# A change to a kernel

A Trainium2 kernel in raw Bass. Each change is traced through the code before it is run; then its result is given, and at the end why.

## The inputs

From the reference program:

~~~python
D_MODEL = 1024
BATCH = 1
SEQ = 1024
DEPTH = 2
N_A = DEPTH // 2
N_B = DEPTH - N_A
RET_HEADS = 4
RET_QK_DIM = D_MODEL // RET_HEADS
RET_V_DIM = 2 * D_MODEL // RET_HEADS
RET_CHUNK = 128
ROPE_BASE = 10000.0
RET_IN_WIDTH = 2 * RET_HEADS * RET_QK_DIM + 2 * RET_HEADS * RET_V_DIM
FOX_HEADS = 16
FOX_HEAD_DIM = D_MODEL // FOX_HEADS
Q_BLOCK = 128
FORGET_BIAS_CENTER = 2.0
D_FF = 4 * D_MODEL
EPS = 1e-6
MAX_POS_OFFSET = 4096
kernel_name = "yoco_retention_forgetting_attention_adaln"
_drawn_inputs = setup_inputs
def setup_inputs(seed: int = 0) -> dict:
    key = jax.random.key(seed)
    ks = jax.random.split(key, 24)
    f32 = jnp.float32
    D = D_MODEL
    def w(k, shape, fan_in, s=1.0):
        return jax.random.normal(k, shape, f32) * (s * fan_in ** -0.5)
    def gain(k, shape):
        return 1.0 + 0.02 * jax.random.normal(k, shape, f32)
    x = jax.random.normal(ks[0], (BATCH, SEQ, D), f32)
    c = jax.random.normal(ks[1], (BATCH, D), f32)
    offset = jax.random.randint(ks[2], (BATCH, 1), 0, MAX_POS_OFFSET, dtype=jnp.int32)
    positions = offset + jnp.arange(SEQ, dtype=jnp.int32)[None, :]
    return {
        "x": x,
        "c": c,
        "positions": positions,
        "norm_mix_gain": gain(ks[3], (DEPTH, D)),
        "norm_mlp_gain": gain(ks[4], (DEPTH, D)),
        "w_ada": w(ks[5], (DEPTH, D, 6 * D), D, 0.5),
        "b_ada": 0.02 * jax.random.normal(ks[6], (DEPTH, 6 * D), f32),
        "w_mlp_in": w(ks[7], (DEPTH, D, D_FF), D),
        "w_mlp_out": w(ks[8], (DEPTH, D_FF, D), D_FF),
        "ret_w_in": w(ks[9], (N_A, D, RET_IN_WIDTH), D),
        "ret_norm_gain": gain(ks[10], (N_A, RET_HEADS, RET_V_DIM)),
        "ret_w_out": w(ks[11], (N_A, RET_HEADS * RET_V_DIM, D), RET_HEADS * RET_V_DIM),
        "kv_norm_gain": gain(ks[12], (D,)),
        "kv_w_ada": w(ks[13], (D, 2 * D), D, 0.5),
        "kv_b_ada": 0.02 * jax.random.normal(ks[14], (2 * D,), f32),
        "kv_w": w(ks[15], (D, 2 * D + FOX_HEADS), D),
        "forget_bias": FORGET_BIAS_CENTER + 0.1 * jax.random.normal(ks[16], (FOX_HEADS,), f32),
        "k_norm_gain": gain(ks[17], (FOX_HEAD_DIM,)),
        "fox_w_in": w(ks[18], (N_B, D, 2 * D), D),
        "q_norm_gain": gain(ks[19], (N_B, FOX_HEAD_DIM)),
        "fox_w_out": w(ks[20], (N_B, D, D), D),
    }
def setup_inputs(seed=0):
    import zlib
    import numpy as np
    out = dict(_drawn_inputs(seed))
    spreads = {}
    factors = {'norm_mix_gain': 7.494,
     'norm_mlp_gain': 4.746,
     'ret_norm_gain': 8.0,
     'kv_norm_gain': 31.413,
     'kv_b_ada': 8.0,
     'forget_bias': 8.0,
     'k_norm_gain': 32.922,
     'q_norm_gain': 32.906}
    for name, (base, spread) in spreads.items():
        noise = np.random.default_rng([zlib.crc32(name.encode()), seed]).standard_normal(out[name].shape)
        drawn = base * np.exp(spread * noise) if base else spread * noise
        out[name] = __import__('jax').numpy.asarray(drawn.astype(out[name].dtype))
    for name, factor in factors.items():
        out[name] = (out[name] * factor).astype(out[name].dtype)
    return out
~~~

## The kernel

This version passes the check below. Parts that the changes do not touch are left out, as marked.

~~~python
from contextlib import ExitStack
import numpy as np
import concourse.bass as bass
from concourse import mybir
ALU = mybir.AluOpType
ACT = mybir.ActivationFunctionType
AX = mybir.AxisListType
F32 = mybir.dt.float32
F32R = mybir.dt.float32r
BF16 = mybir.dt.bfloat16
I32 = mybir.dt.int32
P = 128
D = 1024
S = 1024
KT = D // P
HALF = 512
RET_HEADS = 4
RET_DK = D // RET_HEADS
# ... lines 19 to 41 left out
class Tally:
    def __init__(self, sem):
        self.sem, self.n, self.run = sem, 0, 0
    def add(self, ins):
# ... lines 46 to 57 left out
def build(nc, x, vec_a, vec_b, forget_bias, positions, w_ada, kv_w_ada, w_mlp_in, w_mlp_out, ret_w_in,
          ret_w_out, kv_w, fox_w_in, fox_w_out, ret_decay, out):
    with ExitStack() as ctx:
        def sem(name):
            return ctx.enter_context(nc.semaphore(name))
        def sb(name, shape, dt=F32):
            return ctx.enter_context(nc.sbuf_tensor(name, shape, dt))
        def region(nbytes, *layouts):
            base, sets = nc.sbuf_base, []
            for layout in layouts:
                with ExitStack() as scope:
                    sets.append([scope.enter_context(nc.sbuf_tensor(n, s, d)) for n, s, d in layout])
                    assert nc.sbuf_base - base <= nbytes + 64, (layout[0][0], nc.sbuf_base - base)
            sb(f"region_of_{layouts[0][0][0]}", [P, nbytes // 4])
# ... lines 72 to 78 stand in the diff
             ("rg", [P, VT, S], F32), ("rdec", [P, 388], F32), ("qdec", [P, 260], F32),
             ("rs", [P, 2, 384], F32), ("k_tok", [P, 2, HALF], F32), ("qd", [P, 2, 768], F32)],
            [("q1", [P, 3, S], F32R), ("k1", [P, 3, S], F32R), ("q2", [P, 3, S], F32R), ("k2", [P, 3, S], F32R),
# ... lines 82 to 91 stand in the diff
            [("z_hi", [P, 4, S], F32R), ("z_lo", [P, 4, S], F32R)],
            [("stage", [P, 6, S], F32), ("cosT", [P, S], F32), ("sinT", [P, S], F32)],
            [("under_stage", [P, 6, S], F32), ("wf", [P, KT, P], F32R)],
# ... lines 95 to 97 left out
            [("above_sq", [P, 4, S], F32), ("sq_low", [P, 2, S], F32R)])
        w_raw = sb("w_raw", [P, 2, 2048])
        w_hi = sb("w_hi", [P, 2, 2048], F32R)
# ... lines 101 to 107 stand in the diff
        one_col = sb("one_col", [P, 1])
        ident_b = sb("ident_b", [P, P], BF16)
        mask_b = sb("mask_b", [P, P], BF16)
        ada = sb("ada", [P, 112])
# ... lines 112 to 118 left out
        x_sums = sb("x_sums", [P, 8])
        f_bias = sb("f_bias", [FOX_HEADS, 1])
        chunk_decay = sb("chunk_decay", [P, 1])
        rstd = low_tiles[:, 0, :]
# ... lines 123 to 130 stand in the diff
        y_ret = misc[:, 0:2, :].rearrange("p a (b n) -> p (a b) n", n=HALF)
        y_sq = misc[:, 2, :].rearrange("p (b n) -> p b n", n=HALF)
        z_ret = misc[:, 3, :].rearrange("p (b n) -> p b n", n=HALF)
        rstd_ret = misc[:, 4, 0:HALF]
# ... lines 135 to 153 left out
        def half(hf):
            return slice(hf * HALF, (hf + 1) * HALF)
# ... lines 156 to 165 left out
        def scratch(name, shape):
            return nc.dram_tensor(name, shape, F32, kind="Internal").ap()
        qk_s = scratch("qk_s", (16, P, S))
        g_s = scratch("g_s", (16, P, S))
        v_s = scratch("v_s", (S, 2 * D))
        fk_hi_s, fk_lo_s = scratch("fk_hi_s", (8, P, S)), scratch("fk_lo_s", (8, P, S))
# ... lines 172 to 178 stand in the diff
        stage_dma = [sem(f"stage_dma{i}") for i in range(8)]
        w_loaded = [sem(f"w_loaded{i}") for i in range(2)]
        ada_first_loaded = [sem(f"ada_first_loaded{i}") for i in range(8)]
# ... lines 182 to 184 left out
        w_begun = sem("w_begun")
        a_full, a_free = sem("a_full"), sem("a_free")
# ... lines 187 to 199 left out
        z_ready, z_hi_done, z_lo_done = sem("z_ready"), sem("z_hi_done"), sem("z_lo_done")
# ... lines 201 to 219 left out
        s_full, s_read, max_split_done, max_loaded = (
            sem("s_full"), sem("s_read"), sem("max_split_done"), sem("max_loaded"))
        st_full, exp_done, pv_done = sem("st_full"), sem("exp_done"), sem("pv_done")
# ... lines 223 to 232 stand in the diff
        z_last_loaded = sem("z_last_loaded")
        C = 2 * P
        KT_BANK = (7, 4, 5)
        fox_blocks = [(hf, b, max(P * b, HALF * hf), HALF * (hf + 1) - max(P * b, HALF * hf))
# ... lines 237 to 268 left out
        xin = [stage[:, t, :] for t in range(6)] + [w_raw[:, 1, 0:S], low_tiles[:, 0, :]]
        squared = misc[:, 0:2, :]
        T_SLOT = 4
        ADA_PIECES = ((0, 2), (2, 4), (4, 5), (5, 6), (6, 7), (7, 8))
# ... lines 273 to 295 stand in the diff
            for e in pieces_of[n][:-1]:
                n_mid += 1
                mid_of[e] = n_mid
            for m in range(4):
                for at in ADDS[i]:
                    before = tile_adds.get((at, m), 0)
# ... lines 302 to 305 left out
        def ring_a(t, slot):
            if slot == RING_X:
                return xa_hi[:] if t is w_hi else xa_lo[:]
            return t[:, slot // 2, slot % 2 * S:slot % 2 * S + S]
        def ring_b(t, slot):
# ... lines 311 to 326 stand in the diff
                eng.wait_ge(o_full, layer * 4 * NP + 4 * n + 4)
            else:
                eng.wait_ge(piece_used, layer * N_MID + mid_of[e])
        block = ctx.enter_context(nc.Block())
        @block.sync
        def _(sp):
# ... lines 333 to 335 left out
            def load_pair(p, slot, src, first=False):
                if not first:
                    sp.wait_ge(lo_done, p - 1)
                dst = w_raw[:, slot, :].rearrange("p (k m) -> p k m", k=src.shape[1])
                sp.dma_start(dst, src).then_inc(w_loaded[slot], 16)
# ... lines 341 to 382 left out
            def mlp_loads(base, layer):
                with sp.Fori(0, 8) as s:
# ... lines 385 to 444 stand in the diff
            with sp.Fori(0, 2) as i:
                for j in range(2):
                    load_pair(i * 2 + (W_FK + j), j, in_pair(kv_w, i * 512 + 256 * j))
            with sp.Fori(0, 2) as i:
# ... lines 449 to 453 left out
            def save_max(h):
                sp.wait_ge(s_read, h * 9 + 9)
                for n in range(2):
                    row = fox_tiles(h)[2][68 + n:69 + n, :].bitcast(F32)
                    sp.dma_start(row, max_rows[8 * n:8 * n + 8, :]).then_inc(max_loaded, 16)
            for g in range(2):
                for j in range(2):
                    load_pair(g * 2 + (W_FOX + j), j, out_pair(fox_w_out, g * 512, j))
                for h in range(9) if g == 0 else range(9, FOX_HEADS):
                    if h == 0:
                        sp.wait_ge(h_part_free, 1)
                        for dst, src in head_parts(1)[:4]:
                            sp.dma_start(dst, src).then_inc(second_qk_loaded, 16)
                    save_max(h)
            mlp_loads(W_MLP1, 1)
            for t in range(8):
                if t in (5, 7):
                    sp.wait_ge(out_copied, t // 2 - 1)
                else:
                    sp.wait_ge(a_free, A_OUT + (t if t < 5 else 5) + 1)
# ... lines 474 to 476 left out
        def _(pool):
            pool.dma_start(misc[:, 3, :].bitcast(I32), positions.partition_broadcast(P)).then_inc(pos_loaded, 16)
# ... lines 479 to 506 left out
            def sum_squares(a):
                for hf in range(2):
                    squares_before, sums_before = 16 * a - 8 + 8 * hf, 13 * (a - 1) + 7 * hf
                    for k in range(1, 8 - hf):
# ... lines 511 to 513 left out
                        before = squared[:, 0, half(hf)] if k == 1 else rstd[:, half(hf)]
# ... lines 515 to 534 left out
            for dst, src in ((rk_first[:], qk_s[8:10, :, 0:HALF].rearrange("a p n -> p a n")),
                             (rq_first[:], qk_s[0:2, :, 0:HALF].rearrange("a p n -> p a n")),
                             (rv_first[:], v_s[0:HALF, 0:RET_DV].rearrange("(b p) n -> p b n", p=P))):
                pool.dma_start(dst, src).then_inc(ret_first_loaded, 16)
# ... lines 539 to 558 left out
            for dst, src in ((rq[:, :, upper], qk_s[0:2, :, upper].rearrange("a p n -> p a n")),
                             (rk[:, :, upper], qk_s[8:10, :, upper].rearrange("a p n -> p a n")),
                             (rv[:, 4:8, :], v_s[upper, 0:RET_DV].rearrange("(b p) n -> p b n", p=P))):
                pool.dma_start(dst, src).then_inc(ret_second_loaded, 16)
# ... lines 563 to 565 left out
            with pool.Fori(1, RET_HEADS) as h:
                wait_run(d_full, h * 16 - 15)
                load_head(h)
                wait_run(y_used, h * 8)
# ... lines 570 to 617 stand in the diff
            def spill_heads(hi_s, lo_s, u_base):
                with pool.Fori(0, 2) as i:
# ... lines 620 to 629 left out
            for dst, at, row in ((gate_k_s, 0, f_hi_row), (gate_k_s, 1, f_lo_row), (gate_k_s, 2, plus_row),
# ... lines 631 to 633 left out
                pool.dma_start(dst[:, at, :], row).then_inc(f_saved, 16)
            spill_heads(fq_hi_s, fq_lo_s, 8)
            def load_qk(h, done, first=0):
                for dst, src in head_parts(h)[first:]:
                    pool.dma_start(dst, src).then_inc(done, 16)
            def load_v(h):
                at = h % 2 * 64
                rows = fv_s.rearrange("(b p) n -> p b n", p=P)[:, :, h * 64:h * 64 + 64]
                dst, done = (fv_first, first_v_loaded) if h == 0 else (fv[:, h % 2], fox_v_loaded[h % 2])
                pool.dma_start(dst[:, :, at:at + 64], rows).then_inc(done, 16)
# ... lines 644 to 682 left out
        def _(act):
            def log_and_exp():
                nc.scalar.preload_act_table_set("natural_log_exp_and_others")
            def prep(p, slot, first=False):
                act.wait_ge(w_loaded[slot], (p // 2) * 16 + 16 if isinstance(p, int) else p * 8 + (16 - 8 * slot))
                if not first:
                    act.wait_ge(w_begun, p)
                nc.scalar.activation(w_hi[:, slot, :], w_raw[:, slot, :], ACT.Copy).then_inc(hi_done, 1)
            def square(a, hf, k, d_end):
                act.wait_ge(d_free, d_end - 16 + 8 * hf + k + 2)
                if k >= 2:
                    act.wait_ge(sq_used, 13 * (a - 1) + 7 * hf + max(k - 2, 1))
                nc.scalar.activation(squared[:, k % 2, half(hf)], xT[:, k, half(hf)], ACT.Square)\
                  .then_inc(sq_ready, 1)
# ... lines 697 to 783 left out
            def ret_head(h, first=False):
                decay = rdec_first if first else rdec
                def keys(c):
                    act.wait_ge(kt_full, h * 3 + c + 1)
                    for b in range(2):
                        part, at = slice(b * C, b * C + C), 384 - P * b
# ... lines 790 to 794 left out
                def square(hf, v):
                    if v >= 2:
                        act.wait_ge(ysq_added, h * 6 + (3 * hf + 1))
                    if hf == 0:
                        act.wait_ge(y_copied, h * 8 + (v + 1))
                    nc.scalar.activation(y_sq[:, v % 2, :], y_ret[:, v, :] if hf == 0 else bank[v], ACT.Square)\
                      .then_inc(y_squared, 1)
                def root(hf):
                    sums = bank[7 if hf else 4]
# ... lines 804 to 808 left out
                def z_high(hf):
                    for v in range(VT):
                        act.wait_ge(z_ready, h * 8 + (4 * hf + v + 1))
                        nc.scalar.activation(z_hi[:, v, hf * HALF:(hf + 1) * HALF], z_ret[:, v % 2, :], ACT.Copy)\
                          .then_inc(z_hi_done, 1)
                keys(0)
                prep(h * 2 + (W_RET + 1), 1)
                for d in range(2):
                    act.wait_ge(kv_full, h * 6 + d + 1)
                    nc.scalar.activation(ret_state[:, d, :], bank[6 + d], ACT.Copy).then_inc(first_state_done, 1)
# ... lines 819 to 843 left out
            def mlp(layer, w_base, a_base, ready_base, z_base):
                def slice_(s, fin=False):
                    for j in range(4):
                        if j == 0:
                            prep(s * 2 + (w_base + 1), 1)
                        if j == 2 and not fin:
                            prep(s * 2 + (w_base + 2), 0)
                        act.wait_ge(a_full, s * 4 + (a_base + j + 1))
# ... lines 852 to 898 stand in the diff
            def head_norm_phase(trips, w_base, a_base, slot_base, u_base, between=None):
                def evac_head(i, j):
                    evac(i * 4 + a_base, j, (a_base + j) % 2, i * 16 + slot_base)
                def head_squares(i, j):
                    act.wait_ge(a_free, i * 4 + (a_base + j + 1))
# ... lines 904 to 912 left out
                def head_high(i, j):
# ... lines 914 to 916 left out
                    nc.scalar.activation(qk_hi[:, j % 2, :], stage[:, j, :], ACT.Copy).then_inc(qk_hi_done, 1)
# ... lines 918 to 977 left out
            def inverse_sum(h, n):
                sums = slice(64 - 64 * (h % 2), 128 - 64 * (h % 2))
# ... lines 980 to 986 left out
            def z_high(pr, n):
                cols = slice(HALF * n, HALF * (n + 1))
                act.wait_ge(y_gated, pr * 4 + n + 3)
                nc.scalar.activation(z_hi[:, pr % 4, cols], y_fox[:, cols], ACT.Copy).then_inc(z_hi_done, 1)
# ... lines 991 to 1013 left out
        def _(dve):
            step = Tally(dve_step)
            TT, TS, STT = nc.vector.tensor_tensor, nc.vector.tensor_scalar, nc.vector.scalar_tensor_tensor
# ... lines 1017 to 1019 left out
            def prep(p, slot):
                dve.wait_ge(hi_done, p + 1)
                TT(w_lo[:, slot, :], w_raw[:, slot, :], w_hi[:, slot, :].bitcast(F32), ALU.subtract)\
                    .then_inc(lo_done, 1)
# ... lines 1024 to 1200 left out
            def ret_head(h, add, first=False):
# ... lines 1202 to 1236 left out
                def z_low(hf, v):
                    cols = slice(hf * HALF, (hf + 1) * HALF)
                    n = h * 8 + (4 * hf + v + 1)
                    dve.wait_ge(z_hi_done, n)
                    TT(z_lo[:, v, cols], z_ret[:, v % 2, :], z_hi[:, v, cols].bitcast(F32), ALU.subtract)\
                        .then_inc(z_lo_done, 1)
                def add_squares(hf, v):
# ... lines 1244 to 1246 left out
                    before = y_sq[:, 0, :] if v == 1 else y_acc
# ... lines 1248 to 1280 left out
            def whole_head(h, first=False):
                def add(q):
# ... lines 1283 to 1291 left out
                whole_head(h)
            step.end(RET_HEADS - 2)
# ... lines 1294 to 1325 stand in the diff
                        dve.wait_ge(o_full, layer * 4 * NP + 4 * n + m + 1)
                        for (mh, th), before, _ in adds_of[n, m]:
                            if before:
                                dve.wait_ge(o_read, layer * N_ADD + before)
                            f = 4 * mh + m
                            x_half = xT[:, f, half(th)]
                            STT(out=x_half, in0=bank[at + m], scalar=ada[:, gate + f:gate + f + 1],
                                in1=x_half, op0=ALU.mult, op1=ALU.add).then_inc(o_read, 1)
# ... lines 1334 to 1353 stand in the diff
            next_input(2, 2, 0, D_FOX, ADA0 + 40, RING_MLP, W_FK, ADAKV + 8, KV_G)
            def head_norms(trips, w_base, a_base, u_base, gain_at, tiles_free, between=None):
                def apply(u, j):
                    dve.wait_ge(hrstd_done, u + (j + 1))
                    STT(out=stage[:, j, :], in0=stage[:, j, :], scalar=vec[:, gain_at:gain_at + 1],
                        in1=stage[:, T_SLOT + j % 2, :], op0=ALU.mult, op1=ALU.mult).then_inc(hn_done, 1)
                def low(u, j):
                    dve.wait_ge(qk_hi_done, u + (j + 1))
                    TT(stage[:, j, :], stage[:, j, :], qk_hi[:, j % 2, :].bitcast(F32), ALU.subtract)\
                        .then_inc(qk_lo_done, 1)
                def split_squares(u, j):
# ... lines 1365 to 1367 left out
                    TT(sq_low[:, j % 2, :], stage[:, T_SLOT + j % 2, :], sq_high[:, j % 2, :].bitcast(F32),
                       ALU.subtract).then_inc(hsq_low_done, 1)
# ... lines 1370 to 1435 left out
            def y_gate(h, n):
                cols = slice(HALF * n, HALF * (n + 1))
                mine, sums = (slice(64 * p, 64 * p + 64) for p in (h % 2, 1 - h % 2))
# ... lines 1439 to 1447 left out
            def z_low(pr, n):
                cols = slice(HALF * n, HALF * (n + 1))
                dve.wait_ge(z_hi_done, Z_FOX + pr * 2 + n + 1)
                TT(z_lo[:, pr % 4, cols], y_fox[:, cols], z_hi[:, pr % 4, cols].bitcast(F32), ALU.subtract)\
                    .then_inc(z_lo_done, 1)
# ... lines 1453 to 1512 left out
        def _(pe):
# ... lines 1514 to 1528 left out
            def in_unit(p, slot, u, a_job, a_par):
                if u == 0:
                    pe.wait_ge(lo_done, p + 1)
                pe.wait_ge(a_free, a_job - 1)
                outs = (bank[2 * a_par], bank[2 * a_par + 1])
                for k in range(KT):
                    split_product(outs, in_part(w_hi, slot, u, k), in_part(w_lo, slot, u, k), h_hi, h_lo, k,
                                  KT - 1, w_begun if (u == 0 and k == 0) else None, a_full)
# ... lines 1537 to 1694 left out
            def ret_head(h, after=None, first=False):
                def of(c):
                    return (rq_first, rk_first, rv_first) if first and c < 2 else (rq, rk, rv)
                def turn(c):
# ... lines 1699 to 1705 left out
                    for b in range(2):
                        for d in range(2):
                            tokens, at = slice((2 * c + b) * P, (2 * c + b + 1) * P), b * C + d * P
# ... lines 1709 to 1712 left out
                def score(c):
# ... lines 1714 to 1721 left out
                    q, k, _ = of(c)
# ... lines 1723 to 1740 left out
                def inside(c):
# ... lines 1742 to 1744 left out
                    v, at = of(c)[2], C * (c % 2)
# ... lines 1746 to 1752 left out
                def across(c):
# ... lines 1754 to 1758 left out
                    at = C * (c % 2)
# ... lines 1760 to 1784 left out
                def z_ready(hf, k):
# ... lines 1786 to 1792 left out
                out_halves(h * 2 + W_RET, h * 16 + D_RET, RING_RET, 1, z_ready, then, begun=True)
            ret_head(0, first=True)
            with pe.Fori(1, RET_HEADS - 1) as h:
# ... lines 1796 to 1803 stand in the diff
                    i, at = P_OF[n][1], (n + 1) % 2 * 4
                    for e in pieces_of[n]:
                        slot = ring_of[e][0]
                        pe.wait_ge(ring_a_lo, layer * NE + e + 1)
                        pe.wait_ge(ring_b_lo, layer * NE + e + 1)
                        for k in range(2):
# ... lines 1810 to 1812 left out
                            for m in range(4):
# ... lines 1814 to 1823 left out
                                if last:
                                    mm.then_inc(o_full, 1)
# ... lines 1826 to 1832 stand in the diff
                for n in range(NP):
                    if n == 1:
                        pe.wait_ge(a_free, a_base + 32)
# ... lines 1836 to 1840 left out
                pe.wait_ge(o_read, layer * N_ADD + adds_of[NP - 2, 3][-1][2])
                out_halves(w_base + 16, d_base, RING_MLP, 0, lambda hf, k: pe.wait_ge(z_lo_done, z_base + k + 1), then)
# ... lines 1843 to 1860 left out
            pe.wait_ge(a_free, A_FF - 1)
# ... lines 1862 to 1872 left out
            def score_tile(h, t):
# ... lines 1874 to 1887 left out
                dst, mine, w = score_pair(h, t), slice(i * P, (i + 1) * P), P * (i + 1)
# ... lines 1889 to 1900 left out
            def logits(h, n):
# ... lines 1902 to 1908 left out
                dst, keys, cols = bank[4 + e % 2][:, 0:w], slice(b * P, (b + 1) * P), slice(q0, q0 + w)
# ... lines 1910 to 2002 left out
    half = RET_DK // 2
# ... lines 2004 to 2030 left out
~~~

## The check

Each version is built for the chip and then run in the instruction-level simulator with its race detector on. The run must end, and the outputs must be finite and agree with the reference within bounds. A version can fail by a data race, a semaphore race, a deadlock, NaN or inf, wrong values, a read of memory that it has not written, or a refusal by the build. The simulator fills memory that was never written with NaN and refuses most reads of bytes that still belong to an earlier tile.

## Change 1, to the kernel above

~~~diff
--- before.py
+++ after.py
@@ -72,7 +72,7 @@
             return sets
         xT = sb("xT", [P, KT, S])
         ((h_hi, h_lo), (rq, rk, rv, rg, rdec, qdec, rs, k_tok, qd), (q1, k1, q2, k2, fv, fog, row_mask), (out_stage,),
-         (ada_first,), (z_raw, a_raw), (_, xb_hi, _, xb_lo, _, xa_lo, _, xa_hi)) = region(
+         (ada_first,), (a_bufs,), (_, xa_hi, _, xa_lo)) = region(
             64 * 1024,
             [("h_hi", [P, KT, S], F32R), ("h_lo", [P, KT, S], F32R)],
             [("rq", [P, 2, S], F32), ("rk", [P, 2, S], F32), ("rv", [P, 8, RET_DV], F32),
@@ -82,10 +82,9 @@
              ("fv", [P, 2, 8, P], F32), ("fog", [P, S], F32), ("row_mask", [P, S], BF16)],
             [("out_stage", [P, 8, S], F32)],
             [("ada_first", [P, 2 * KT, S], F32)],
-            [("z_raw", [P, 6, 4 * HALF], F32), ("a_raw", [P, 2, 4 * HALF], F32)],
-            [("below_xb_hi", [P, S], F32), ("xb_hi", [P, S], F32R), ("below_xb_lo", [P, S], F32), ("xb_lo", [P, S], F32R),
-             ("below_xa_lo", [P, 9, S], F32), ("xa_lo", [P, S], F32R), ("below_xa_hi", [P, S], F32),
-             ("xa_hi", [P, S], F32R)])
+            [("a_bufs", [P, 4, 8 * HALF], F32)],
+            [("below_xa_hi", [P, 7, S], F32), ("xa_hi", [P, S], F32R), ("below_xa_lo", [P, 7, S], F32),
+             ("xa_lo", [P, S], F32R)])
         (z_hi, z_lo), (stage, cosT, sinT), (_, wf), (_, q2_first, k2_first), (
             _, rq_first, rk_first, rv_first), (_, sq_low) = region(
             32 * 1024,
@@ -101,7 +100,8 @@
         w_lo = sb("w_lo", [P, 2, 2048], F32R)
         (misc,), (sq_high,), (q1_first, k1_first) = region(
             20 * 1024, [("misc", [P, 5, S], F32)], [("sq_high", [P, 2, S], F32R)], [("q1_first", [P, S], F32R), ("k1_first", [P, S], F32R)])
-        low_tiles = sb("low_tiles", [P, 2, S])
+        (low_tiles,), (xb_hi, xb_lo) = region(
+            8 * 1024, [("low_tiles", [P, 2, S], F32)], [("xb_hi", [P, S], F32R), ("xb_lo", [P, S], F32R)])
         ident = sb("ident", [P, P])
         mean_all = sb("mean_all", [P, P])
         mean_head = sb("mean_head", [P, P], F32R)
@@ -123,8 +123,9 @@
         ada_row = misc[0:1, 4, :]
         rows_a, rows_b = low_tiles[0:112, 1, 0:P], low_tiles[0:67, 1, P:2 * P]
         wf_raw = low_tiles[:, 1, 2 * P:3 * P].rearrange("p (k n) -> p k n", n=FOX_HEADS)
-        relu_out = misc[:, 2:4, :]
-        sq_out = misc[:, 0:2, :]
+        relu_out = low_tiles[:]
+        t_stage = misc[:, 0:4, :].rearrange("p a (b n) -> p (a b) n", n=HALF)
+        z_tail = misc[:, 0:4, :]
         ada_raw = misc[:, 0:2, :]
         ada_acc = misc[:, 2, :]
         ada_rest = misc[:, 3, :]
@@ -172,7 +173,7 @@
         fq_hi_s, fq_lo_s = scratch("fq_hi_s", (8, P, S)), scratch("fq_lo_s", (8, P, S))
         og_s = scratch("og_s", (8, P, S))
         fv_s = scratch("fv_s", (S, D))
-        z_s = scratch("z_s", (32, P, S))
+        t_s, z_s = scratch("t_s", (7, 14, P, HALF)), scratch("z_s", (4, P, S))
         gate_k_s, gate_q_s = scratch("gate_k_s", (FOX_HEADS, 6, S)), scratch("gate_q_s", (FOX_HEADS, 4, S))
         const_step, const_ready, mean_ready = sem("const_step"), sem("const_ready"), sem("mean_ready")
         small_loaded, pos_loaded, wf_loaded = sem("small_loaded"), sem("pos_loaded"), sem("wf_loaded")
@@ -223,10 +224,10 @@
         log_done, inv_done, y_read, y_gated = sem("log_done"), sem("inv_done"), sem("y_read"), sem("y_gated")
         ones_set, row_mask_set = sem("ones_set"), sem("row_mask_set")
         out_copied, out_done = sem("out_copied"), sem("out_done")
-        z_spilled = [sem(f"z_spilled{i}") for i in range(2)]
+        t_spilled, z_spilled, t_done = sem("t_spilled"), sem("z_spilled"), sem("t_done")
         blk_a_loaded = [sem(f"blk_a_loaded{i}") for i in range(4)]
-        blk_b_loaded = [sem(f"blk_b_loaded{i}") for i in range(4)]
-        sum_a_done, sum_b_done = sem("sum_a_done"), sem("sum_b_done")
+        piece_b_loaded = [sem(f"piece_b_loaded{i}") for i in range(5)]
+        sum_a_done = sem("sum_a_done")
         ring_a_hi, ring_a_lo = sem("ring_a_hi"), sem("ring_a_lo")
         ring_b_hi, ring_b_lo = sem("ring_b_hi"), sem("ring_b_lo")
         piece_used, o_full, o_read = sem("piece_used"), sem("o_full"), sem("o_read")
@@ -273,23 +274,27 @@
         ROW_PIECES = 2
         LAST_OG_ORDER, LAST_OG_FREE = (1, 4, 7, 2, 0, 3, 5, 6), 4
         V_ORDER, FV_ORDER = (0, 1, 2, 3, 4, 5, 6, 7), (2, 3, 4, 5, 6, 7, 0, 1)
-        SLABS = (4, 4, 4, 2)
+        SLABS = (8, 6)
         NS, NP = len(SLABS), 7 * len(SLABS)
         P_OF = [(b, i) for b in range(NS) for i in range(7)]
         ADDS = (((0, 0),), ((0, 0),), ((0, 1),), ((1, 1),), ((1, 0), (1, 1)), ((0, 1),), ((1, 0),))
         RING_X = 4
-        ring_of, pieces_of, holder = [], [], {}
+        ring_of, pieces_of, holder, src_of, src_holder = [], [], {}, [], {}
         for b, kh in enumerate(SLABS):
             for i in range(7):
                 mine = []
-                for _ in range(kh // 2):
+                for part in range(kh // 2):
                     e = len(ring_of)
-                    slot = e % 4 if kh == 4 else (RING_X, 2, 3, 0, 1, 2, 3)[i]
+                    slot = e % 4 if b == 0 else RING_X if (i, part) == (0, 0) else (e - 1) % 4
                     ring_of.append((slot, holder.get(slot)))
                     holder[slot] = e
+                    src = 4 if e < 4 else e % 4
+                    src_of.append((src, src_holder.get(src), sum(t == src for t, _, _ in src_of) + 1))
+                    src_holder[src] = e
                     mine.append(e)
                 pieces_of.append(mine)
         NE = len(ring_of)
+        SRC_LOADS = [sum(t == src for t, _, _ in src_of) for src in range(5)]
         prod_of = {e: n for n, mine in enumerate(pieces_of) for e in mine}
         mid_of, adds_of, tile_adds, n_mid, n_add = {}, {}, {}, 0, 0
         for n, (b, i) in enumerate(P_OF):
@@ -311,16 +316,17 @@
             if slot == RING_X:
                 return xb_hi[:] if t is z_hi else xb_lo[:]
             return t[:, slot, :]
-        z_last = [z_raw[:, 2 + k, S:] for k in range(4)]
-        def blk_a(n):
-            return (w_raw[:, 0, :], w_raw[:, 1, :], a_raw[:, 0, :], a_raw[:, 1, :],
-                    misc[:, 0:2, :].rearrange("p a n -> p (a n)"), misc[:, 2:4, :].rearrange("p a n -> p (a n)"))[n]
-        def blk_b(b, n):
-            return low_tiles[:].rearrange("p a n -> p (a n)") if (b, n) == (0, 0) else z_raw[:, n, :]
-        PROD_A, PROD_B = (0, 1, 5, 4, 2, 1, 3), (0, 2, 5, 4, 1, 3, 2)
-        SUM_A, SUM_B = {2: 2, 3: 1, 4: 3, 5: 4}, {2: 2, 3: 1, 4: 3, 6: 4}
+        blk_a = [w_raw[:].rearrange("p a n -> p (a n)")] + [a_bufs[:, n, :] for n in (1, 0, 2, 3)]
+        z_last = [a_bufs[:, 3, k * S:k * S + S] for k in range(4)]
+        A11, A12, A21, A22, S1 = range(5)
+        PROD_A = (A11, A12, A11, S1, A21, A12, A22)
+        SUMS = ((S1, A21, A22, ALU.add), (A21, A11, A21, ALU.subtract), (A11, S1, A11, ALU.subtract),
+                (A12, A12, A11, ALU.subtract))
+        SUM_OF = {3: 0, 4: 1, 2: 2, 5: 3}
         def split_done(layer, b, i):
             return layer * NE + pieces_of[b * 7 + i][-1] + 1
+        def sums_done(layer, b, n, x):
+            return layer * 4 * sum(SLABS) // 2 + 4 * sum(SLABS[:b]) // 2 + n * (SLABS[b] // 2) + x + 1
         def wait_piece_free(eng, layer, e):
             n = prod_of[e]
             if e == pieces_of[n][-1]:
@@ -385,60 +391,66 @@
                     for j in range(2):
                         load_pair(s * 2 + (base + j), j, in_pair(w_mlp_in[layer], s * 512 + 256 * j))
                 a_end = (A_MLP0, A_MLP1)[layer] + 32
-                def load_a(b, n):
+                def load_a(b, n, parts=(0, 1)):
                     kh, mh, kp = SLABS[b], n // 2, n % 2
-                    row = (8 * b + kh * kp) * P
-                    src = w_mlp_out[layer][row:row + kh * P, mh * HALF:mh * HALF + HALF]
-                    sp.dma_start(blk_a(n)[:, 0:kh * HALF].rearrange("p (k n) -> p k n", k=kh),
-                                 src.rearrange("(k p) n -> p k n", p=P)).then_inc(blk_a_loaded[n], 16)
-                def load_b(b, n):
-                    kh, kp, th = SLABS[b], n // 2, n % 2
-                    kt = 8 * b + kh * kp
-                    for i in range(2):
-                        sp.wait_ge(z_spilled[i], layer * 256 + 16 * ((kt + kh) // 2))
-                    src = z_s[kt:kt + kh, :, half(th)]
-                    sp.dma_start(blk_b(b, n)[:, 0:kh * HALF].rearrange("p (k n) -> p k n", k=kh),
-                                 src.rearrange("k p n -> p k n")).then_inc(blk_b_loaded[n], 16)
+                    row, each = (0, 16)[b] * P, kh // 2
+                    src = w_mlp_out[layer][row:row + 2 * kh * P, mh * HALF:mh * HALF + HALF]
+                    src = src.rearrange("(k two p) n -> two p k n", two=2, p=P)[kp]
+                    for x in parts:
+                        dst = blk_a[n][:, x * each * HALF:(x + 1) * each * HALF].rearrange("p (k n) -> p k n", n=HALF)
+                        sp.dma_start(dst, src[:, x * each:x * each + each, :]).then_inc(blk_a_loaded[n], 16)
+                def load_b(e):
+                    n = prod_of[e]
+                    b, i = P_OF[n]
+                    src, before, _ = src_of[e]
+                    first = (0, 8)[b] + 2 * pieces_of[n].index(e)
+                    if before is not None:
+                        sp.wait_ge(ring_b_lo, layer * NE + before + 1)
+                    sp.dma_start(misc[:, src, :].rearrange("p (k n) -> p k n", n=HALF),
+                                 t_s[i, first:first + 2].rearrange("k p n -> p k n")).then_inc(piece_b_loaded[src], 16)
                 sp.wait_ge(xn_ready, 16 * (1, 4)[layer] + 16)
-                load_b(0, 0)
+                sp.wait_ge(t_spilled, layer * 224 + 128)
+                load_b(0)
                 sp.wait_ge(lo_done, base + 15)
-                load_a(0, 0)
+                load_a(0, A11, (0,))
+                load_b(1)
                 sp.wait_ge(lo_done, base + 16)
-                load_a(0, 1)
+                load_a(0, A11, (1,))
+                load_b(2)
+                load_b(3)
                 sp.wait_ge(a_full, a_end)
-                load_b(0, 2)
-                load_a(0, 2)
-                load_a(0, 3)
-                load_b(0, 1)
-                load_b(0, 3)
-                for b in range(1, NS):
-                    if b > 1:
-                        sp.wait_ge(sum_b_done, layer * 4 * NS + 4 * (b - 1) + 1)
-                        sp.wait_ge(ring_b_lo, split_done(layer, b - 1, 0))
-                    load_b(b, 0)
-                    sp.wait_ge(sum_a_done, layer * 4 * NS + 4 * (b - 1) + 3)
-                    sp.wait_ge(ring_a_lo, split_done(layer, b - 1, 0))
-                    load_a(b, 0)
-                    sp.wait_ge(ring_b_lo, split_done(layer, b - 1, 4))
-                    load_b(b, 1)
-                    sp.wait_ge(ring_a_lo, split_done(layer, b - 1, 4))
-                    load_a(b, 2)
-                    sp.wait_ge(ring_b_lo, split_done(layer, b - 1, 5))
-                    load_b(b, 3)
-                    sp.wait_ge(ring_a_lo, split_done(layer, b - 1, 5))
-                    load_a(b, 1)
-                    sp.wait_ge(ring_b_lo, split_done(layer, b - 1, 6))
-                    load_b(b, 2)
-                    sp.wait_ge(ring_a_lo, split_done(layer, b - 1, 6))
-                    load_a(b, 3)
-                for i in range(2):
-                    sp.wait_ge(z_spilled[i], layer * 256 + 256)
+                load_a(0, A12, (0,))
+                sp.wait_ge(t_spilled, layer * 224 + 224)
+                sp.wait_ge(z_spilled, layer * 64 + 64)
+                load_b(4)
+                load_b(5)
+                load_a(0, A12, (1,))
+                load_a(0, A21)
+                load_a(0, A22)
+                for n in range(1, NP):
+                    b, i = P_OF[n]
+                    for e in pieces_of[n]:
+                        if e >= 6:
+                            load_b(e)
+                    if b:
+                        continue
+                    if i == 3:
+                        sp.wait_ge(sum_a_done, sums_done(layer, b, 3, SLABS[b] // 2 - 1))
+                        sp.wait_ge(ring_a_lo, split_done(layer, b, 2))
+                        load_a(1, A11)
+                    if i == 5:
+                        sp.wait_ge(ring_a_lo, split_done(layer, b, 4))
+                        load_a(1, A21)
+                    if i == 6:
+                        sp.wait_ge(ring_a_lo, split_done(layer, b, 5))
+                        load_a(1, A12)
+                        sp.wait_ge(ring_a_lo, split_done(layer, b, 6))
+                        load_a(1, A22)
+                sp.wait_ge(ring_a_lo, split_done(layer, 1, 3))
+                sp.wait_ge(o_full, layer * 4 * NP + 4 * 8)
                 for k in range(4):
-                    sp.dma_start(z_last[k], z_s[28 + k]).then_inc(z_last_loaded, 16)
-                sp.wait_ge(sum_a_done, layer * 4 * NS + 4 * NS)
-                sp.wait_ge(ring_a_lo, split_done(layer, NS - 1, 0))
+                    sp.dma_start(z_last[k], z_s[k]).then_inc(z_last_loaded, 16)
                 load_pair(base + 16, 0, out_pair(w_mlp_out[layer], 28 * P, 0))
-                sp.wait_ge(ring_a_lo, split_done(layer, NS - 1, 5))
                 load_pair(base + 17, 1, out_pair(w_mlp_out[layer], 28 * P, 1), first=True)
             mlp_loads(W_MLP0, 0)
             sp.dma_start(wf_raw, in_w(kv_w)[:, :, 2 * D:2 * D + FOX_HEADS]).then_inc(wf_loaded, 16)
@@ -570,48 +582,14 @@
                 load_gate(h)
             def mlp(layer):
                 ready = (Z_MLP0, ZR_MLP1)[layer]
-                with pool.Fori(0, 8) as s:
-                    for j in range(4):
-                        pool.wait_ge(const_ready, 3)
-                        pool.wait_ge(z_ready, s * 4 + (ready + j + 1))
-                        pool.dma_start(z_s[bass.ds(s * 4 + j, 1)].rearrange("a p n -> p (a n)"), sq_out[:, j % 2, :])\
-                            .then_inc(z_spilled[j % 2], 16)
-                for i in range(2):
-                    pool.wait_ge(z_spilled[i], layer * 256 + 256)
-                for b, kh in enumerate(SLABS):
-                    w, at = kh * HALF, layer * 4 * NS + 4 * b
-                    def sum_a(n, out, x, y, op):
-                        nc.gpsimd.tensor_tensor(blk_a(out)[:, 0:w], blk_a(x)[:, 0:w], blk_a(y)[:, 0:w], op)\
-                            .then_inc(sum_a_done, 1)
-                    def sum_b(n, out, x, y):
-                        nc.gpsimd.tensor_tensor(blk_b(b, out)[:, 0:w], blk_b(b, x)[:, 0:w], blk_b(b, y)[:, 0:w],
-                                                ALU.subtract).then_inc(sum_b_done, 1)
-                    def loaded(sems, n):
-                        pool.wait_ge(sems[n], 16 * (layer * NS + b + 1))
-                    loaded(blk_b_loaded, 0)
-                    loaded(blk_b_loaded, 1)
-                    if b:
-                        pool.wait_ge(ring_b_lo, split_done(layer, b - 1, 3))
-                    sum_b(1, 4, 1, 0)
-                    loaded(blk_a_loaded, 2)
-                    loaded(blk_a_loaded, 3)
-                    if b:
-                        pool.wait_ge(ring_a_lo, split_done(layer, b - 1, 3))
-                    sum_a(1, 4, 2, 3, ALU.add)
-                    loaded(blk_b_loaded, 3)
-                    pool.wait_ge(sum_b_done, at + 1)
-                    sum_b(2, 5, 3, 4)
-                    loaded(blk_a_loaded, 0)
-                    pool.wait_ge(sum_a_done, at + 1)
-                    sum_a(2, 5, 4, 0, ALU.subtract)
-                    sum_b(3, 1, 3, 1)
-                    sum_a(3, 2, 0, 2, ALU.subtract)
-                    pool.wait_ge(ring_a_lo, split_done(layer, b, 1))
-                    pool.wait_ge(sum_a_done, at + 2)
-                    sum_a(4, 1, 1, 5, ALU.subtract)
-                    pool.wait_ge(ring_b_lo, split_done(layer, b, 1))
-                    pool.wait_ge(sum_b_done, at + 2)
-                    sum_b(4, 2, 2, 5)
+                with pool.Fori(0, 14) as i:
+                    pool.wait_ge(const_ready, 3)
+                    pool.wait_ge(t_done, i * 4 + (layer * 56 + 4))
+                    pool.dma_start(t_s[:, bass.ds(i, 1)].rearrange("t a p n -> p t (a n)"), t_stage[:, 0:7, :])\
+                        .then_inc(t_spilled, 16)
+                for k in range(4):
+                    pool.wait_ge(z_ready, ready + 28 + k + 1)
+                    pool.dma_start(z_s[k], z_tail[:, k, :]).then_inc(z_spilled, 16)
             sum_squares(1)
             mlp(0)
             sum_squares(2)
@@ -852,47 +830,42 @@
                         act.wait_ge(z_ready, s * 4 + (ready_base + j - 1))
                         nc.scalar.activation(relu_out[:, j % 2, :], pair[(a_base + j) % 2], ACT.Relu)\
                           .then_inc(a_free, 1)
-                        if fin and j == 2:
-                            act.wait_ge(w_begun, w_base + 16)
-                            high(0)
                 with act.Fori(0, 7) as s:
                     slice_(s)
-                def high(n):
+                def high(e):
+                    n = prod_of[e]
                     b, i = P_OF[n]
-                    for x, e in enumerate(pieces_of[n]):
-                        slot, before = ring_of[e]
-                        cols = slice(x * S, x * S + S)
-                        if before is not None:
-                            wait_piece_free(act, layer, before)
-                        elif slot == RING_X:
-                            act.wait_ge(ring_a_lo, split_done(layer, b - 1, 6))
-                            act.wait_ge(ring_b_lo, split_done(layer, b - 1, 6))
-                        if i in SUM_A:
-                            act.wait_ge(sum_a_done, layer * 4 * NS + 4 * b + SUM_A[i])
-                        else:
-                            act.wait_ge(blk_a_loaded[PROD_A[i]], 16 * (layer * NS + b + 1))
-                        nc.scalar.activation(ring_a(w_hi, slot), blk_a(PROD_A[i])[:, cols], ACT.Copy)\
-                          .then_inc(ring_a_hi, 1)
-                        if i in SUM_B:
-                            act.wait_ge(sum_b_done, layer * 4 * NS + 4 * b + SUM_B[i])
-                        else:
-                            act.wait_ge(blk_b_loaded[PROD_B[i]], 16 * (layer * NS + b + 1))
-                        nc.scalar.activation(ring_b(z_hi, slot), blk_b(b, PROD_B[i])[:, cols], ACT.Copy)\
-                          .then_inc(ring_b_hi, 1)
+                    x = pieces_of[n].index(e)
+                    cols = slice(x * S, x * S + S)
+                    slot, before = ring_of[e]
+                    if before is not None:
+                        wait_piece_free(act, layer, before)
+                    elif slot == RING_X:
+                        act.wait_ge(ring_a_lo, split_done(layer, 0, 4))
+                    if i in SUM_OF:
+                        act.wait_ge(sum_a_done, sums_done(layer, b, SUM_OF[i], x))
+                    else:
+                        act.wait_ge(blk_a_loaded[PROD_A[i]], layer * 64 + b * 32 + (16 if x < SLABS[b] // 4 else 32))
+                    nc.scalar.activation(ring_a(w_hi, slot), blk_a[PROD_A[i]][:, cols], ACT.Copy)\
+                      .then_inc(ring_a_hi, 1)
+                    src, _, nth = src_of[e]
+                    act.wait_ge(piece_b_loaded[src], 16 * (layer * SRC_LOADS[src] + nth))
+                    nc.scalar.activation(ring_b(z_hi, slot), misc[:, src, :], ACT.Copy).then_inc(ring_b_hi, 1)
                 def z_high(k):
                     act.wait_ge(z_last_loaded, layer * 64 + 64)
                     wait_piece_free(act, layer, holder[k])
                     nc.scalar.activation(z_hi[:, k, :], z_last[k], ACT.Copy).then_inc(z_hi_done, 1)
                 slice_(7, fin=True)
+                act.wait_ge(w_begun, w_base + 16)
+                high(0)
+                high(1)
                 act.wait_ge(a_full, a_base + 32)
-                for n in range(1, NP):
-                    high(n)
+                for e in range(2, NE):
+                    high(e)
                 wait_piece_free(act, layer, holder[1])
                 prep(w_base + 16, 0, first=True)
-                z_high(0)
-                z_high(1)
-                z_high(2)
-                z_high(3)
+                for k in range(4):
+                    z_high(k)
                 prep(w_base + 17, 1, first=True)
             mlp(0, W_MLP0, A_MLP0, Z_MLP0, Z_MLP0)
             next_input(2, 2, D_FOX, W_FK)
@@ -1294,32 +1267,59 @@
             ret_head(RET_HEADS - 1, lambda q: add_job(D_MLP0 - 16, q, ADA0 + 16, RING_RET))
             next_input(1, 1, 5, D_MLP0, ADA0 + 16, RING_RET, W_MLP0, ADA0 + 32, MLP_G)
             def mlp(layer, w_base, a_base, z_base, ready_base, gate):
+                def square(s, j, out):
+                    dve.wait_ge(a_free, s * 4 + (a_base + j + 1))
+                    src = relu_out[:, j % 2, :]
+                    if len(out.shape) == 3:
+                        src = src.rearrange("p (b n) -> p b n", n=HALF)
+                    TT(out, src, src, ALU.mult).then_inc(z_ready, 1)
+                def block_sums(i):
+                    at = i * 4 + layer * 56
+                    dve.wait_ge(z_ready, i * 2 + (ready_base + 2))
+                    for n, (out, x, y) in enumerate(((3, 7, 0), (4, 5, 7), (2, 5, 3), (6, 1, 2))):
+                        if n >= 2:
+                            dve.wait_ge(t_done, at + (1 if n == 2 else 3))
+                        TT(t_stage[:, out, :], t_stage[:, x, :], t_stage[:, y, :], ALU.subtract).then_inc(t_done, 1)
                 def slice_(s, fin=False):
                     for j in range(4):
                         if j == 0:
                             prep(s * 2 + (w_base + 1), 1)
                         if j == 2 and not fin:
                             prep(s * 2 + (w_base + 2), 0)
-                        dve.wait_ge(a_free, s * 4 + (a_base + j + 1))
-                        dve.wait_ge(z_spilled[j % 2], s * 32 + (layer * 256 + 16 * (j // 2)))
-                        TT(sq_out[:, j % 2, :], relu_out[:, j % 2, :], relu_out[:, j % 2, :], ALU.mult)\
-                            .then_inc(z_ready, 1)
-                        if fin and j == 2:
-                            low(0)
+                        if fin:
+                            if j == 0:
+                                dve.wait_ge(t_spilled, layer * 224 + 224)
+                            square(s, j, z_tail[:, j, :])
+                            continue
+                        if j % 2 == 0:
+                            dve.wait_ge(t_spilled, s * 32 + (layer * 224 + 8 * j))
+                        square(s, j, t_stage[:, 1:6:4, :] if j % 2 else t_stage[:, 0:8:7, :])
+                        if j % 2:
+                            block_sums(s * 2 + j // 2)
                 with dve.Fori(0, 7) as s:
                     slice_(s)
-                def low(n, which=(0, 1)):
+                slice_(7, fin=True)
+                def low(e):
+                    n = prod_of[e]
                     b, i = P_OF[n]
-                    for x, e in enumerate(pieces_of[n]):
-                        if x not in which:
-                            continue
-                        slot, cols = ring_of[e][0], slice(x * S, x * S + S)
-                        dve.wait_ge(ring_a_hi, layer * NE + e + 1)
-                        TT(ring_a(w_lo, slot), blk_a(PROD_A[i])[:, cols], ring_a(w_hi, slot).bitcast(F32),
-                           ALU.subtract).then_inc(ring_a_lo, 1)
-                        dve.wait_ge(ring_b_hi, layer * NE + e + 1)
-                        TT(ring_b(z_lo, slot), blk_b(b, PROD_B[i])[:, cols], ring_b(z_hi, slot).bitcast(F32),
-                           ALU.subtract).then_inc(ring_b_lo, 1)
+                    x = pieces_of[n].index(e)
+                    slot, cols = ring_of[e][0], slice(x * S, x * S + S)
+                    dve.wait_ge(ring_a_hi, layer * NE + e + 1)
+                    TT(ring_a(w_lo, slot), blk_a[PROD_A[i]][:, cols], ring_a(w_hi, slot).bitcast(F32),
+                       ALU.subtract).then_inc(ring_a_lo, 1)
+                    dve.wait_ge(ring_b_hi, layer * NE + e + 1)
+                    TT(ring_b(z_lo, slot), misc[:, src_of[e][0], :], ring_b(z_hi, slot).bitcast(F32),
+                       ALU.subtract).then_inc(ring_b_lo, 1)
+                def sums(b, n):
+                    out, p, q, op = SUMS[n]
+                    if n == 0:
+                        for m in (A21, A22):
+                            dve.wait_ge(blk_a_loaded[m], layer * 64 + b * 32 + 32)
+                    else:
+                        dve.wait_ge(sum_a_done, sums_done(layer, b, {1: 0, 2: 1, 3: 2}[n], SLABS[b] // 2 - 1))
+                    for x in range(SLABS[b] // 2):
+                        cols = slice(x * S, x * S + S)
+                        TT(blk_a[out][:, cols], blk_a[p][:, cols], blk_a[q][:, cols], op).then_inc(sum_a_done, 1)
                 def add_product(n):
                     at = (n + 1) % 2 * 4
                     for m in range(4):
@@ -1334,20 +1334,22 @@
                 def z_low(k):
                     dve.wait_ge(z_hi_done, z_base + k + 1)
                     TT(z_lo[:, k, :], z_last[k], z_hi[:, k, :].bitcast(F32), ALU.subtract).then_inc(z_lo_done, 1)
-                slice_(7, fin=True)
-                low(1)
-                for n in range(NP):
-                    if n + 2 < NP:
-                        low(n + 2, (0,))
-                    add_product(n)
-                    if n + 2 < NP:
-                        low(n + 2, (1,))
-                    if n == NP - 2:
-                        prep(w_base + 16, 0)
-                        z_low(0)
-                        z_low(1)
-                        z_low(2)
-                z_low(3)
+                for n, (b, i) in enumerate(P_OF):
+                    for x, e in enumerate(pieces_of[n]):
+                        low(e)
+                        if (i, x) == (1, 0):
+                            sums(b, 0)
+                            sums(b, 1)
+                    if n:
+                        add_product(n - 1)
+                    if i == 1:
+                        sums(b, 2)
+                        sums(b, 3)
+                prep(w_base + 16, 0)
+                for k in range(4):
+                    if k == 3:
+                        add_product(NP - 1)
+                    z_low(k)
                 prep(w_base + 17, 1)
                 dve.wait_ge(o_read, layer * N_ADD + N_ADD)
             mlp(0, W_MLP0, A_MLP0, Z_MLP0, Z_MLP0, ADA0 + 40)
@@ -1796,8 +1798,12 @@
                 ret_head(h)
             ret_head(RET_HEADS - 1, sums_after(1))
             def mlp(layer, w_base, a_base, d_base, z_base, b, between, after):
-                def slice_(s, between=None):
-                    in_two_units(s * 2 + w_base, 0, s * 4 + a_base, a_base % 2, b, between)
+                def slice_(s, between=None, two=False):
+                    if two:
+                        in_two_units(s * 2 + w_base, 0, s * 4 + a_base, a_base % 2, b, between)
+                    else:
+                        for j in (0, 1):
+                            in_unit(s * 2 + w_base, 0, j, s * 4 + (a_base + j), (a_base + j) % 2)
                     for j in (2, 3):
                         in_unit(s * 2 + (w_base + 1), 1, j % 2, s * 4 + (a_base + j), (a_base + j) % 2)
                 def product(n):
@@ -1826,7 +1832,7 @@
                                 elif k == 1 and m == 3:
                                     mm.then_inc(piece_used, 1)
                 pe.wait_ge(d_free, d_base)
-                slice_(0, between)
+                slice_(0, between, two=True)
                 with pe.Fori(1, 8) as s:
                     slice_(s)
                 pe.wait_ge(d_free, d_base + 1)
~~~

### Trace

1. Hunks in order.
- The 64 KiB region gets `a_bufs` [P,4,4096] in place of `z_raw`/`a_raw`, and `xa_hi`/`xa_lo` move.
- `low_tiles` becomes an 8 KiB region shared with `xb_hi`/`xb_lo`.
- `relu_out` moves to `low_tiles`. `t_stage` and `z_tail` take `misc[:,0:4]`.
- DRAM gains `t_s` (7,14,P,512), and `z_s` shrinks to 4 tiles.
- Semaphores: `t_spilled`, `z_spilled`, `t_done`, `piece_b_loaded[5]`. `sum_b_done` goes.
- `SLABS` becomes (8,6), with new `ring_of`, `src_of`, `PROD_A`, `SUMS`.
- SP: `load_a` in two parts and `load_b` per piece.
- Pool: only spills remain.
- ACT: `high(e)` per piece.
- DVE: makes both kinds of sums.
- PE: `in_unit` after slice 0.

2. Algebra. An even tile writes `t_stage[:, 0:8:7, :]`, rows 0 (B11) and 7 (B12). An odd tile writes `1:6:4`, rows 1 (B21) and 5 (B22). `block_sums` gives 3=B12-B11, 4=B22-B12, 2=B22-row 3, 6=B21-row 2. Old `PROD_B` lists B11, B21, T2, T1, T3, B22, T4, which is rows 0..6. On the A side: S1=A21+A22, A21:=A11-A21, A11:=S1-A11, A12:=A12-A11, and the new `PROD_A` matches the old list. Slab 0 covers k-tiles 0..15, slab 1 covers 16..27, the tail 28..31. Both sides split by parity (`(k two p)` against even/odd tiles). Values agree.

3. Space and overlays. `a_bufs` is 4*16 KiB = 64 KiB. `xa_hi` sits at 28..32 KiB, the fourth piece of `a_bufs[1]` (A12), and `xa_lo` at 60..64 KiB, the fourth piece of S1. Slab 1 fills only three pieces per block. Does ACT write `xa_hi` at e=28 before DVE has read A12 piece 3 for e=23? The printed wait is only `split_done(layer, 0, 4)`. However, `high(27)`, earlier on ACT, has before=23, the last piece of product 5, and waits for `o_full` 24. That needs low(23). Closed.

4. `xb_hi`/`xb_lo` over `low_tiles`: relu tiles are read by DVE squares before any `low`, so split_done(0,4) covers them. After the MLP, `wf_raw` lands in `xb_lo`. SP first waits for `o_full` 4*8, which completes product 7, the only RING_X user. Closed. `relu_out` over `rstd`: the first `a_full` follows products over h, which is derived from `rstd`; exact normalization lines are left out, but the dependency is through h.

5. `t_stage` reuse. Pair i: Pool waits `t_done` 4i+4, DMA adds 16 to `t_spilled`. DVE waits s*32+8j: pair 0 needs 0, pair 1 needs 16, pair 13 (s=6,j=2) needs 208. Only one spill is in flight, so 128 and 224 are unambiguous. `z_tail` begins after 224, and its four spills are awaited in full at 64. Inside `block_sums`, row 3 and row 2 are awaited through `t_done` before being read, and `z_ready` 2i+2 covers the squares. Closed.

6. Ring and progress. NE=28+21=49. e=28 takes RING_X; e=29 takes slot 0 with before=24; e=45..48 hold slots 0..3. Source loads: e=0..3 share `misc[:,4]`, each behind the previous `ring_b_lo`; e=4 onward use `misc[:,e%4]`, each awaiting its predecessor. Can SP stall? `sums(b,0)` needs A21 and A22, issued before load_b(6). At i=3 SP waits for sum 3, which DVE runs at i=1. At the end z_high(3) needs product 13, whose bank needs add_product(11), already run. No cycle appears.

7. A blocks overwritten in place. Sum 2 writes A11 after sum 1 completed through `sum_a_done`; sum 3 waits for sum 2. Product 0 and 1 lows precede them on DVE, and `ring_a_hi` shows that ACT has read. Slab 1 loads wait: A11 for sum 3 and product 2, A21 for product 4, A12 for product 5, A22 for product 6. `z_last` over S1 waits for product 3 of slab 1 and `o_full` 32. Closed.

8. `blk_a_loaded[n]` counts. Each block load issues two DMAs: `for x in parts: ... sp.dma_start(dst, ...).then_inc(blk_a_loaded[n], 16)`. ACT waits `layer * 64 + b * 32 + (16 if x < SLABS[b] // 4 else 32)`. So the early pieces wait for half of the total. Is the first DMA finished before the second may increment?
A11, slab 0: part 1 comes after `load_b(1)`, which waits for `ring_b_lo` 1. That follows high(0), which already waited for 16. Ordered.

9. A12, slab 0: part 0, then `t_spilled` 224, `z_spilled` 64, load_b(4), load_b(5), then part 1. e=4 and e=5 have before=None, so neither waits. Nothing there depends on A12 part 0 landing. high(4) waits for `blk_a_loaded[A12]` >= 16 while both DMAs can be in flight.

10. Slab 1 is plainer. `load_a(1, A11)` uses both parts back to back with no wait between. high(28) has x=0 < 6//4=1, so it waits for 32+16=48. Before the load the semaphore is 32. Sixteen increments may come from part 0, from part 1, or from a mix. The Trainium skill's DMA page says each engine posts its own +1, that completion is not FIFO per issuing engine, and that two DMAs in flight on one semaphore can satisfy a partial wait before the first has landed. A12 and A22 of slab 1 have the same shape. The common SP queue by itself is therefore no order between the increments of two such DMAs.

11. Is any other guard on piece 0 of slab 1 A11? `high(28)` itself reads `blk_a[A11][:, 0:1024]` after that wait and the ring waits; RING_X waits for product 4 lows. `sums` waits for 32 more on A21 and A22 only. `z_last_loaded` is awaited in full and `piece_b_loaded` has one DMA in flight per source.

12. Remaining places. `in_unit(p, 0, j, ...)` keeps `lo_done` for u=0 and `a_free` a_job-1, which frees the pair of banks used two jobs before. Operands of the DVE squares and sums are SBUF fp32 with equal shapes ([P,2,512] for the split square). No fault.

13. Weighing: algebra, overlays, ring order and progress close. The partial wait on `blk_a_loaded` with two unordered DMAs does not, at A12 of slab 0. This is present on the first layer. The forecast is that the detector reports a wait that different DMA increments can meet; the doubt is whether it treats two DMAs of one queue as ordered.

Verdict before the run: it fails with a semaphore race (chance of passing: 32 in 100).

### Result

The version failed with a semaphore race.

~~~text
SemaphoreRace: Activation (I-2460) waits for semaphore $230 blk_a_loaded1 >= 16, which can be met by SP (I-449) (incremented it to 16) and also by SP (I-454) (incremented it to 32): on hardware the wait may pass after either.
~~~

## Trying a fix

Steps 9 and 13 found it: Activation I-2460 is `high(4)` waiting for `blk_a_loaded1 >= 16`; SP I-449 and I-454 are the two A12 DMAs. Step 10 gives the same partial wait in slab 1. Only e < 2, ordered as in step 8, may keep 16; others need 32.

~~~diff
--- before.py
+++ after.py
@@ -846,5 +846,5 @@
                         act.wait_ge(sum_a_done, sums_done(layer, b, SUM_OF[i], x))
                     else:
-                        act.wait_ge(blk_a_loaded[PROD_A[i]], layer * 64 + b * 32 + (16 if x < SLABS[b] // 4 else 32))
+                        act.wait_ge(blk_a_loaded[PROD_A[i]], layer * 64 + b * 32 + (16 if e < 2 else 32))
                     nc.scalar.activation(ring_a(w_hi, slot), blk_a[PROD_A[i]][:, cols], ACT.Copy)\
                       .then_inc(ring_a_hi, 1)
~~~

Every wait but those of pieces 0 and 1 now counts both DMAs of its block. Those two count A11's first DMA, whose increments `high(0)` has seen before `ring_b_lo` lets SP issue the second. No cycle arises: A12's second DMA waits only for spills that `load_b(4)` needed already, and slab 1 issues its parts together. The remaining risk is a fault behind this one, in the overlays or in the reuse of `misc`. Chance of passing: 72 in 100.

The patched version passed the check.

The run confirms that full counts satisfy the race detector for A12 and slab 1; no chip ran the patched version. The patch cures the fault and gives up copying pieces 4 and 5 before their block's second DMA lands. "others need 32" is too strong: pieces 24 and 25 read A22, and ACT has by then passed waits on sums that follow `sums(b, 0)`, which awaits all of A22.

## Why change 1 failed

The deciding rule is that an increment which a wait for a partial count did not count is safe when it is ordered after that wait, or after the increments that the wait counted; it races only when it is ordered after neither. Between the two loads of A12 neither order holds, since one queue does not make the first DMA land before the second. The earlier kernel loaded each block with one DMA and awaited its full count. On a chip ACT could copy a partly landed part 0, so harm is possible; not run.

The trace in hindsight. The forecast was right. Step 9 decided it, with step 8 clearing A11 of slab 0.

Step 6 is false in "`misc[:,e%4]`, each awaiting its predecessor": e=4 to 7 have `before` None, as step 9 says for 4 and 5; from e=4 onward, e=8 is the first to wait.

Step 10 is false in "A12 and A22 of slab 1 have the same shape": A22 is read directly only at i=6, after ACT has passed waits on sums that follow `sums(b, 0)`, which waits for all of A22. No run reported A11 and A12 of slab 1 alone, and the patched version awaits both loads there.

Step 13's doubt about two DMAs of one queue is settled for these two: the checker does not order their increments.

To carry over. When one load is split into several DMAs on a shared semaphore and a consumer waits for part of the total, check that something makes the first DMA land before the second is issued, or that the consumer has already passed a wait which implies that all of them landed; a common queue does neither.
